# A change to a kernel

A Trainium2 kernel in Tile for eight cores. Each change is traced through the code before it is run; then its result is given, and at the end why.

## The inputs

From the reference program:

~~~python
D_MODEL = 2048
BATCH = 1
SEQ = 512
DEPTH = 1
GRID_W = 64
CTX_LEN = 256
MLA_HEADS = 8
MLA_NOPE = 128
MLA_ROPE = 64
MLA_V = 128
Q_LORA = 512
KV_LORA = 256
ROPE_THETA = 10000.0
Q_BLOCK = 128
ML_HEADS = 4
ML_QK = 128
ML_V = 256
ML_INNER = ML_HEADS * ML_V
ML_CONV = 3
CHUNK = 64
N_GATES = 4 * ML_HEADS
D_FF = 5632
FFN_CONV = 3
MIX_WIDTH = MLA_HEADS * MLA_V + ML_INNER
OFF_CKV = Q_LORA
OFF_KR = Q_LORA + KV_LORA
OFF_U = OFF_KR + MLA_ROPE
OFF_V = OFF_U + ML_INNER
OFF_O = OFF_V + ML_INNER
OFF_G = OFF_O + ML_INNER
IN_COLS = OFF_G + N_GATES
ALPHA = (2.0 * DEPTH) ** 0.25
BETA = (8.0 * DEPTH) ** -0.25
EPS = 1e-6
N_MOD = 6
kernel_name = "hybrid_mla_mlstm_convffn_dit"
~~~

The reference program's inputs, by name, type and shape, before any split over the cores:

~~~text
x: bfloat16 [1, 512, 2048]
c: bfloat16 [1, 2048]
ctx: bfloat16 [1, 256, 2048]
c_ctx: bfloat16 [2048]
w_ada: bfloat16 [1, 2048, 12288]
b_ada: bfloat16 [1, 12288]
w_in: bfloat16 [1, 2048, 3920]
g_q: bfloat16 [1, 512]
w_uq: bfloat16 [1, 512, 1536]
g_kv: bfloat16 [1, 256]
w_ukv: bfloat16 [1, 256, 2048]
ml_conv_w: bfloat16 [1, 3, 1024]
ml_conv_b: bfloat16 [1, 1024]
w_mq: bfloat16 [1, 4, 256, 128]
w_mk: bfloat16 [1, 4, 256, 128]
b_gate: bfloat16 [1, 16]
g_hn: bfloat16 [1, 4, 256]
w_out: bfloat16 [1, 2048, 2048]
ln1_g: bfloat16 [1, 2048]
ln1_b: bfloat16 [1, 2048]
w_up: bfloat16 [1, 2048, 11264]
ffn_conv_w: bfloat16 [1, 3, 5632]
ffn_conv_b: bfloat16 [1, 5632]
w_down: bfloat16 [1, 5632, 2048]
ln2_g: bfloat16 [1, 2048]
ln2_b: bfloat16 [1, 2048]
~~~

## The kernel

This version passes the check below. Parts that the changes do not touch are left out, as marked.

~~~python
from contextlib import ExitStack
import numpy as np
import concourse.bass as bass
import concourse.tile as tile
from concourse import mybir
F32 = mybir.dt.float32
BF = mybir.dt.bfloat16
HF = mybir.dt.float16
ACTF = mybir.ActivationFunctionType
ALU = mybir.AluOpType
AX = mybir.AxisListType
ALL = ("core_a", "core_b", "hbm")
GROUPS = [list(range(8))]
ALPHA = 2.0 ** 0.25
EPS = 1e-6
OFF_U, OFF_V, OFF_O, OFF_G = 832, 1856, 2880, 3904
DFF = 5632
FC = 704
def input_shard_spec():
    return {
        "w_uq": (None, None, ALL),
        "w_ukv": (None, None, ALL),
# ... lines 23 to 42 left out
    tab = np.zeros((128, 3 * 512 + 256), np.float16)
# ... lines 44 to 51 left out
def kernel(tc: tile.TileContext, ins: dict, outs: list) -> None:
    nc = tc.nc
    V, S, P, T, Y = nc.vector, nc.scalar, nc.gpsimd, nc.tensor, nc.sync
    pid = Y.partition_id()
# ... lines 56 to 60 left out
    def bc(ap, shape):
        return ap.broadcast_to(shape)
    es = ExitStack()
    with es:
        pw = es.enter_context(tc.sbuf_pool(name="pw", bufs=1))
        ps = es.enter_context(tc.psum_pool(name="ps", bufs=3))
        def big(name, dt=F32):
            return ps.tile([128, 1024 if dt == F32 else 2048], dt, name=name, tag="b", bufs=2)
        def small(name, dt=F32):
            return ps.tile([128, 512 if dt == F32 else 1024], dt, name=name, tag="s", bufs=4)
        def exchange(name, out, in_, **kw):
            with tc.collective(replica_groups=GROUPS, shared_outs=[out], sems=1, stream=name) as cc:
                inc = cc.remote_dma_broadcast_einops(out, in_, remote_sem=cc.sems[0], **kw)
                cc.wait_inc(cc.sems[0], inc, acquire=[out])
        def gather(name, out, in_):
            exchange(name, out, in_, repeat="R p f -> S p R f")
        def scatter(name, out, in_):
            exchange(name, out, in_, rearrange="R p S f -> S p R f")
        def table_set(name, users):
            ld = S.preload_act_table_set(name)
            tc.keep_in_program_order(ld)
            return ld
        csr = pw.tile([128, 2, 16], BF, name="csr")
        cst = pw.tile([128, 2, 16], F32, name="cst")
        cs = pw.tile([128, 16, 2], HF, name="cs")
        tab = pw.tile([128, 1792], HF, name="tab")
        identf = pw.tile([128, 128], F32, name="identf")
        jf = pw.tile([128, 128], F32, name="jf")
        ntri = pw.tile([128, 2, 128], F32, name="ntri")
        onesf = pw.tile([128, 128], F32, name="onesf")
        idl = pw.tile([128, 128], BF, name="idl")
        idh = pw.tile([128, 128], HF, name="idh")
        ida = pw.tile([128, 128], HF, name="ida")
        onesb = pw.tile([128, 3, 128], HF, name="onesb")
        va = pw.tile([96, 128], BF, name="va")
        vb = pw.tile([128, 128], BF, name="vb")
        ve = pw.tile([10, 128], BF, name="ve")
        VE = pw.tile([128, 10], F32, name="VE")
        VA = pw.tile([128, 96], F32, name="VA")
        VB = pw.tile([128, 128], F32, name="VB")
        wout = pw.tile([128, 2, 2048], BF, name="wout")
        xo = pw.tile([128, 2, 16, 32], HF, name="xo")
        dupm, swpm = tab[:, 1536:1664], tab[:, 1664:1792]
        pbs = ExitStack()
        pb = pbs.enter_context(tc.sbuf_pool(name="pb", bufs=1, side="right"))
        def after(dma, inst):
            tc.add_manual_dep(dma.ins, inst.ins.name, mybir.DependencyInfo(mybir.DependencyClass.Sync, mybir.DependencyReason.DATA), reason="paced load")
        paced = []
        def paced_load(out, in_, dep=None):
            d = Y.dma_start(out=out, in_=in_)
            if dep is not None:
                after(d, dep)
            if len(paced) >= 3:
                after(d, paced[-3])
            paced.append(d)
        order = ExitStack()
        ET = mybir.EngineType
        order.enter_context(tc.manual_schedule(engines={ET.PE, ET.DVE, ET.Activation, ET.SP}))
        lat_off = Y.snap(pid * 128 + (pid // 7) * 2896)
        Y.dma_start(out=csr[:, 0, :], in_=ins["c"][0].rearrange("(p k) -> p k", p=128))
        Y.dma_start(out=csr[:, 1, :], in_=ins["c_ctx"][:].rearrange("(p k) -> p k", p=128))
        S.dma_start(out=va[:], in_=ins["b_ada"][0].rearrange("(r c) -> r c", c=128))
        S.preload_act_table_set("silu_and_others")
        S.dma_start(out=ve[0:3, :], in_=ins["ml_conv_w"][0])
        S.dma_start(out=ve[3:4, :], in_=ins["ml_conv_b"][:])
        S.dma_start(out=ve[4:8, :], in_=ins["g_q"][0].rearrange("(r c) -> r c", c=128))
        S.dma_start(out=ve[8:10, :], in_=ins["g_kv"][0].rearrange("(r c) -> r c", c=128))
        bg16 = pb.tile([128, 16], BF, name="bg16")
        S.dma_start(out=bg16[:], in_=bc(ins["b_gate"][0:1, :], [128, 16]))
        xn = pw.tile([128, 6, 2048], BF, name="xn", tag="A")
        xns = [xn[:, t, :] for t in range(6)]
        def load_x(t):
            src = ins["x"][0, t * 128:(t + 1) * 128, :] if t < 4 else ins["ctx"][0, (t - 4) * 128:(t - 3) * 128, :]
            return Y.dma_start(out=xn[:, t, :], in_=src)
        wada = ins["w_ada"][0].rearrange("(p k) n -> p k n", k=16)
        ada1 = [pw.tile([128, 12, 512], BF, name="ada1", tag="C"), pw.tile([128, 4, 512], BF, name="ada1b", tag="C2")]
        win = ins["w_in"][0].rearrange("(k p) n -> p k n", p=128)
        wz = pw.tile([128, 16, 512], BF, name="wz", tag="D")
        w_lat, w_u, w_o, w_v = (wz[:, :, 128 * i:128 * i + 128] for i in range(4))
        wq_r = pb.tile([128, 4, 192], BF, name="wq_r", tag="t15", bufs=2)
        wkv = pb.tile([128, 2, 256], BF, name="wkv")
        wmq = pb.tile([128, 2, 128], BF, name="wmq")
        wmk = pb.tile([128, 2, 128], BF, name="wmk")
# ... lines 144 to 160 left out
        def diag_select(t, pattern, cm, op, fill, base=0):
            P.affine_select(t, t, pattern=pattern, compare_op=op, fill=fill, base=base, channel_multiplier=cm)
# ... lines 163 to 177 left out
        sel33 = pb.tile([33, 2, 128], F32, name="sel33")
# ... lines 179 to 181 left out
        GP = pb.tile([128, 6, 33], F32, name="GP")
        P.memset(GP[:], 0.0)
        epsT = pb.tile([128, 1], F32, name="epsT")
# ... lines 185 to 188 left out
        ub = pb.tile([128, 772], HF, name="ub", tag="s3", bufs=4)
        V.memset(ub[:], 0.0)
        v1 = pb.tile([128, 6, 130], HF, name="v1")
        V.memset(v1[:, :, 128:130], 1.0)
        xT = pw.tile([128, 16, 768], HF, name="xT", tag="B")
        def trans(t):
            for g in range(2):
                tp = ps.tile([128, 8, 128], BF, name="tp", tag="s", bufs=4)
                for k in range(8):
                    T.transpose(tp[:, k, :], xns[t][:, (8 * g + k) * 128:(8 * g + k + 1) * 128], idl[:])
                if g == 0:
                    S.copy(xT[:, 0:8, t * 128:(t + 1) * 128], tp[:])
                else:
                    V.tensor_copy(xT[:, 8:16, t * 128:(t + 1) * 128], tp[:])
        trans(0)
        tv = ps.tile([128, 1024], BF, name="tv", tag="s", bufs=4)
        T.transpose(tv[:, 0:96], va[:], idl[0:96, 0:96])
        V.tensor_copy(VA[:], tv[:, 0:96])
        tv2 = ps.tile([128, 1024], BF, name="tv2", tag="s", bufs=4)
        T.transpose(tv2[:, 0:10], ve[:], idl[0:10, 0:10])
        V.tensor_copy(VE[:], tv2[:, 0:10])
        mps = [ps.tile([128, 2, 512], F32, name=f"mp{i}", tag="b", bufs=2) for i in range(2)]
# ... lines 211 to 213 left out
        ms = pb.tile([128, 8], F32, name="ms")
        mg = pb.tile([128, 8, 8], F32, name="mg")
# ... lines 216 to 220 left out
        mod1 = pb.tile([128, 32, 2], F32, name="mod1")
# ... lines 222 to 224 left out
        hT = xT
        for h in range(2):
            P.tensor_copy(xo[:, h], xT[:, :, bass.ds(pid_p * 32 + h * 256, 32)])
        def modulate(e, k, a, b, c):
            if e is S:
                S.activation(hT[:, k, a:b], xT[:, k, a:b], ACTF.Identity, scale=mod1[:, 16 + k, c:c + 1], bias=mod1[:, k, c:c + 1])
            else:
                e.tensor_scalar(hT[:, k, a:b], xT[:, k, a:b], mod1[:, 16 + k, c:c + 1], mod1[:, k, c:c + 1], ALU.mult, ALU.add)
# ... lines 233 to 236 left out
        def proj(name, w):
            za, zb = small(name + "a"), small(name + "b")
            for k in range(16):
                T.matmul(za[:], w[:, k, :], hT[:, k, 0:512], start=(k == 0), stop=(k == 15))
            for k in range(16):
                T.matmul(zb[:, 0:256], w[:, k, :], hT[:, k, 512:768], start=(k == 0), stop=(k == 15))
            return za, zb
        a2a = pw.tile([128, 16, 768], BF, name="a2a", tag="A")
        a2b = pw.tile([128, 16, 256], BF, name="a2b", tag="R", bufs=2)
        def load_a2a(h, dep):
            paced_load(a2a[:, 4 * h:4 * h + 4, :], wada[:, 4 * h:4 * h + 4, bass.ds(pid * 1024 + 4096, 768)], dep)
        load_a2a(0, dl[3])
        bg4 = pb.tile([128, 4], F32, name="bg4")
        V.tensor_copy(bg4[:].unsqueeze(2), bg16[:].rearrange("p (g h) -> p g h", h=4)[:, :, bass.ds(mh_v, 1)])
        lat = pb.tile([128, 768], HF, name="lat", tag="t15", bufs=2)
        latg = pw.tile([128, 8, 768], HF, name="latg", tag="X", bufs=2)
        za, zb = proj("zl", w_lat)
        V.tensor_copy(lat[:, 0:512], za[:])
        gather("lat", latg[:, :, 0:512], lat[:, 0:512])
        lat_done = S.copy(lat[:, 512:768], zb[:, 0:256])
        gather("latc", latg[:, :, 512:768], lat[:, 512:768])
        after(Y.dma_start(out=wq_r[:], in_=ins["w_uq"][0].rearrange("(k p) n -> p k n", p=128)), lat_done)
        Y.dma_start(out=wkv[:], in_=ins["w_ukv"][0].rearrange("(k p) n -> p k n", p=128))
        Y.dma_start(out=tab[:], in_=tab_d[:])
        Y.dma_start(out=wmq[:], in_=ins["w_mq"][0, 0].rearrange("(c p) n -> p c n", p=128))
        Y.dma_start(out=wmk[:], in_=ins["w_mk"][0, 0].rearrange("(c p) n -> p c n", p=128))
        load_a2a(1, None)
        paced_load(w_v, win[:, :, bass.ds(pid * 128 + OFF_V, 128)])
        za, zb = proj("zu", w_u)
        S.copy(ub[:, 1:513], za[:])
        ub_done = S.copy(ub[:, 515:771], zb[:, 0:256])
        u1 = pb.tile([128, 770], F32, name="u1", tag="s3", bufs=4)
        us = pb.tile([128, 770], HF, name="us")
        V.tensor_scalar(u1[:], ub[:, 1:771], VE[:, 1:2], VE[:, 3:4], ALU.mult, ALU.add)
        ue = pb.tile([128, 770], F32, name="ue", tag="s3", bufs=4)
        wq = pb.tile([128, 4, 256], HF, name="wq")
        for k in range(4):
            gq = VE[:, 4 + k:5 + k]
            P.tensor_scalar(wq[:, k, 0:192], wq_r[:, k, :], gq, None, ALU.mult)
            sv = wq_r[:, k, 128:192].rearrange("p (g h f) -> p g h f", g=2, h=2)
            dv = wq[:, k, 192:256].rearrange("p (g h f) -> p g h f", g=2, h=2)
            P.tensor_scalar(dv, sv[:, :, ::-1, :], gq, None, ALU.mult)
        wkh = pb.tile([128, 2, 256], HF, name="wkh")
        for k in range(2):
            P.tensor_scalar(wkh[:, k, :], wkv[:, k, :], VE[:, 8 + k:9 + k], None, ALU.mult)
        zo = small("zo")
        def o_proj(b):
            for k in range(16):
                T.matmul(zo[:, b * 128:(b + 1) * 128], hT[:, k, b * 128:(b + 1) * 128], w_o[:, k, :], start=(k == 0), stop=(k == 15))
        o_proj(0)
        zg = small("zg")
        zgv = zg[:, 0:24].rearrange("p (j g) -> p g j", g=4)
        gsel = idh[:, 112:128].rearrange("p (g h) -> p g h", h=4)[:, :, bass.ds(mh_t, 1)].rearrange("p g o -> p (g o)")
        for j, c in enumerate((4, 5, 0, 1, 2, 3)):
            T.matmul(zg[:, 4 * j:4 * j + 4], latg[:, 7, c * 128:(c + 1) * 128], gsel, start=True, stop=True)
        gs = pb.tile([128, 4, 6], F32, name="gs")
# ... lines 293 to 300 left out
        la = pb.tile([128, 2, 6], F32, name="la")
        lf = pb.tile([128, 2, 6], F32, name="lf")
        lc = pb.tile([128, 2, 6], F32, name="lc")
# ... lines 304 to 309 left out
        for d in range(2):
            V.tensor_tensor_scan(lc[:, d, :], onesf[:, 0:6], lf[:, d, :], 0.0, ALU.mult, ALU.add)
        Bp = small("Bp")
        Bv = Bp[:, 0:12].rearrange("p (d j) -> p d j", d=2)
        for d in range(2):
            T.matmul(Bv[:, d, :], ntri[:, d, :], lf[:, d, :], start=True, stop=False)
            T.matmul(Bv[:, d, :], onesf[:], lc[:, d, :], start=False, stop=True)
        sqk = pb.tile([128, 2, 768], HF, name="sqk", tag="s3", bufs=4)
        V.tensor_tensor(sqk[:], latg[:, 4:6, :], latg[:, 4:6, :], ALU.mult)
        V.tensor_scalar(ue[:], ue[:], 1e30, 1.0, ALU.min, ALU.add)
        so = pb.tile([128, 4, 128], HF, name="so")
        sof = so[:].rearrange("p b d -> p (b d)")
        S.activation(ue[:], ue[:], ACTF.Ln)
        ueh = pb.tile([128, 770], HF, name="ueh", tag="t15", bufs=2)
        S.activation(ueh[:], ue[:], ACTF.Exp, scale=-1.0)
        S.copy(sof, zo[:])
        Gn = pb.tile([128, 2, 6], F32, name="Gn")
        V.tensor_tensor(Gn[:], ig, Bv, ALU.subtract)
        gr = small("gr")
        T.matmul(gr[:, 0:6], jf[:], Gn[:, 1, :], start=True, stop=True)
        V.tensor_copy(GP[:, :, 0], Gn[:, 0, :])
        Bs = pb.tile([128, 2, 6], F32, name="Bs")
        V.tensor_copy(Bs[:], Bv)
        V.tensor_copy(GP[:, :, 32], gr[:, 0:6])
        sqq = pb.tile([128, 4, 512], HF, name="sqq", tag="PT")
        V.tensor_tensor(sqq[:], latg[:, 0:4, 0:512], latg[:, 0:4, 0:512], ALU.mult)
        rp = big("rp")
        for j in range(6):
            T.matmul(rp[0:33, j * 128:(j + 1) * 128], GP[:, j, :], identf[:], start=True, stop=True)
        rk = big("rk")
        for a, b in ((0, 512), (512, 768)):
# ... lines 341 to 343 left out
        ug = pw.tile([128, 8, 770], HF, name="ug", tag="X", bufs=2)
# ... lines 345 to 348 left out
        Y.dma_start(out=vb[92:93, :], in_=ins["g_hn"][0])
# ... lines 350 to 353 left out
        Y.dma_start(out=vb[79:82, 0:64], in_=ins["ffn_conv_w"][0, :, 640:704])
        Y.dma_start(out=vb[82:87, :], in_=ins["ffn_conv_b"][0, 0:640].rearrange("(r c) -> r c", c=128))
        Y.dma_start(out=vb[87:88, 0:64], in_=ins["ffn_conv_b"][:, 640:704])
        paced_load(wout[:, 0, :], ins["w_out"][0, bass.ds(pid * 128, 128), :])
        paced_load(wout[:, 1, :], ins["w_out"][0, bass.ds(pid * 128 + 1024, 128), :])
        Mr = pw.tile([128, 768], F32, name="Mr", tag="C2")[0:33]
        V.tensor_tensor_scan(Mr[:], bc(onesf[0:33, 0:1], [33, 768]), rp[0:33, 0:768], 0.0, ALU.mult, ALU.max)
        rkv = pb.tile([128, 768], F32, name="rkv", tag="s3", bufs=4)
        S.activation(rkv[:], rk[:, 0:768], ACTF.Ln, bias=epsT[:, 0:1])
        rkb = pb.tile([128, 768], HF, name="rkb", tag="t15", bufs=2)
        S.activation(rkb[:], rkv[:], ACTF.Exp, scale=-0.5)
        zvs = {}
        def v_mm(c):
            if c % 3 == 0:
                zvs[c // 3] = small("zv")
            zv = zvs[c // 3]
            for k in range(16):
                T.matmul(zv[:, c % 3 * 128:c % 3 * 128 + 128], hT[:, k, c * 128:(c + 1) * 128], w_v[:, k, :], start=(k == 0), stop=(k == 15))
            if c % 3 == 2:
                S.copy(v1[:, c - 2:c + 1, 0:128], zv[:, 0:384].rearrange("p (c d) -> p c d", d=128))
        v_mm(0)
        v_mm(1)
        ckn = pb.tile([128, 2, 768], HF, name="ckn", tag="s3", bufs=4)
        V.tensor_tensor(ckn[:], latg[:, 4:6, :], bc(rkb[:].unsqueeze(1), [128, 2, 768]), ALU.mult)
        Wf = pw.tile([128, 6144], HF, name="Wf", tag="C")
        Wv = Wf[:].rearrange("p (c d t) -> p c d t", c=6, d=2)
        Mn = pb.tile([33, 512], F32, name="Mn", tag="s3", bufs=4)
# ... lines 381 to 384 left out
        def gcol(c, d):
            j = (c + 2) % 6 if d == 0 else 5 - c
            return Gn[:, d, j:j + 1]
        def decay_weights(h):
            b0, hs = 2 * h, h * 256
            Mb = ps.tile([128, 2, 256], F32, name="Mb", tag="s", bufs=4)
            for d in range(2):
                T.matmul(Mb[:, d, :], sel33[:, d, :], Mx[d][:, hs:hs + 256], start=True, stop=True)
            Dt = pb.tile([128, 2, 2, 128], F32, name="Dt", tag="s3", bufs=4)
            for d in range(2):
                gv = Gn[:, 0, 2 + b0:4 + b0] if d == 0 else Gn[:, 1, 4 - b0:6 - b0][:, ::-1]
                V.tensor_tensor(Dt[:, d], Mb[:, d, :].rearrange("p (c t) -> p c t", c=2), bc(gv.unsqueeze(2), [128, 2, 128]), ALU.subtract)
                sg = 1 if d == 0 else -1
                P.affine_select(Dt[:, d], Dt[:, d], pattern=[[0, 2], [sg, 128]], compare_op=ALU.is_ge, fill=1e9, base=0, channel_multiplier=-sg)
            for c in (4, 5):
                for d in range(2):
                    S.activation(Wv[:, c, d, hs:hs + 256], Mb[:, d, :], ACTF.Exp, scale=-1.0, bias=gcol(c, d))
            return Mb, Dt
        def decay_weights_b(h, Mb, Dt):
            b0, hs = 2 * h, h * 256
            for c in range(4):
                d, a, b = (0, 0, 256) if c < b0 else (0, 128, 256) if c == b0 else (1, 0, 128) if c == b0 + 1 else (1, 0, 256)
                S.activation(Wv[:, c, d, hs + a:hs + b], Mb[:, d, a:b], ACTF.Exp, scale=-1.0, bias=gcol(c, d))
            for d in range(2):
                o = b0 * 1152 + d * 512
                dst = Wf[:, o:o + 1152 + 128]
                for i in range(2):
                    S.activation(dst[:, i * 1152:i * 1152 + 128], Dt[:, d, i, :], ACTF.Exp, scale=-1.0)
        def decay_scores(h):
            b0, hs = 2 * h, h * 256
            qks = {}
            for c0 in (4, 0, 2):
                qk = ps.tile([128, 2, 256], F32, name="qk", tag="s", bufs=4)
                for i in range(2):
                    T.matmul(qk[:, i, :], mk[:, (c0 + i) * 128:(c0 + i + 1) * 128], mq[:, hs:hs + 256], start=True, stop=True)
                if c0 == 4:
                    w = Wv[:, 4:6, :, hs:hs + 256]
                    V.tensor_tensor(w, w, bc(qk[:].unsqueeze(2), [128, 2, 2, 256]), ALU.mult)
                elif c0 == b0:
                    for c, d, a, b in ((0, 0, 0, 256), (1, 1, 0, 256), (1, 0, 128, 256), (0, 1, 0, 128)):
                        w = Wv[:, c0 + c, d, hs + a:hs + b]
                        V.tensor_tensor(w, w, qk[:, c, a:b], ALU.mult)
                else:
                    w = Wv[:, c0:c0 + 2, 0 if c0 < b0 else 1, hs:hs + 256]
                    V.tensor_tensor(w, w, qk[:], ALU.mult)
        dw0 = decay_weights(0)
        v_mm(2)
        qpa, qpb = small("qpa"), small("qpb")
        for j, qp in enumerate((qpa, qpb)):
            for k in range(4):
                T.matmul(qp[:], wq[:, k, j * 128:(j + 1) * 128], latg[:, k, 0:512], start=(k == 0), stop=(k == 3))
        qn = pb.tile([128, 512], HF, name="qn")
        qr = pb.tile([128, 512], HF, name="qr")
        V.tensor_copy(qn[:], qpa[:])
        V.tensor_tensor(qr[:], qpb[:], tab[:, 1024:1536], ALU.mult)
        PT = pb.tile([128, 6, 512], HF, name="PT", tag="PT")
        aT = pb.tile([128, 512], HF, name="aT")
        mixT = pb.tile([128, 512], HF, name="mixT")
        hmx = pb.tile([128, 4, 128], F32, name="hmx")
        probs = {}
        def scores(q):
            sp = ps.tile([128, 2, 512], F32, name="sp", tag="b", bufs=2)
            for h in range(2):
                T.matmul(sp[:, h, 0:384], qn[:, q * 128:(q + 1) * 128], kn[:, h * 384:(h + 1) * 384], start=True, stop=False)
                T.matmul(sp[:, h, 0:384], qr[:, q * 128:(q + 1) * 128], kr[:, h * 384:(h + 1) * 384], start=False, stop=True)
            mx = pb.tile([128, 4], F32, name="mx", tag="mx", bufs=4)
            V.tensor_reduce(mx[:, 0:1], sp[:, :, 0:384], AX.XY, ALU.max)
            V.scalar_tensor_tensor(mx[:, 1:2], mx[:, 0:1], -1.0, sc[:, q:q + 1], ALU.mult, ALU.mult)
            pr = pb.tile([128, 768], HF, name="pr", tag="pr", bufs=2)
            S.activation(pr[:].rearrange("p (h n) -> p h n", h=2), sp[:, :, 0:384], ACTF.Exp, scale=sc[:, q:q + 1], bias=mx[:, 1:2], accum_out=mx[:, 2:3])
            probs[q] = (pr, mx)
        def prob_t(q):
            pr, mx = probs[q]
            V.reciprocal(mx[:, 3:4], mx[:, 2:3])
            dg = pb.tile([128, 128], HF, name="dg", tag="dg", bufs=4)
            V.tensor_scalar(dg[:], idh[:], mx[:, 3:4], None, ALU.mult)
            for g in range(2):
                tp = small("ptp")
                for i in range(3):
                    c = 3 * g + i
                    T.matmul(tp[:, i * 128:(i + 1) * 128], pr[:, c * 128:(c + 1) * 128], dg[:], start=True, stop=True)
                dst = PT[:, 3 * g:3 * g + 3, q * 128:(q + 1) * 128]
                srcv = tp[:, 0:384].rearrange("p (c n) -> p c n", c=3)
                if g == 0:
                    V.tensor_copy(dst, srcv)
                else:
                    S.copy(dst, srcv)
        def mla_out(h):
            ap_ = small("ap")
            for c in range(6):
                T.matmul(ap_[:, 0:256], av[:, c, :], PT[:, c, h * 256:(h + 1) * 256], start=(c == 0), stop=(c == 5))
            S.copy(aT[:, h * 256:(h + 1) * 256], ap_[:, 0:256])
        def mlstm_half(h):
            st = pb.tile([128, 2, 2], F32, name="st", tag="st", bufs=2)
            for i in range(2):
                b = 2 * h + i
                npt = ps.tile([128, 2, 256], F32, name="npt", tag="s", bufs=4)
                for d in range(2):
                    cl = [4, 5] + (list(range(0, b + 1)) if d == 0 else list(range(b, 4)))
                    for n, c in enumerate(cl):
                        T.matmul(npt[:, d, 0:129], Wv[:, c, d, b * 128:(b + 1) * 128], v1[:, c, 0:129], start=(n == 0), stop=(n == len(cl) - 1))
                rr = pb.tile([128, 2], F32, name="rr", tag="rr", bufs=2)
                S.activation(rr[:].unsqueeze(2), npt[:, :, 128:129], ACTF.Abs)
                V.tensor_tensor(rr[:], rr[:], ec[:, b, :], ALU.max)
                V.reciprocal(rr[:], rr[:])
                h1 = pb.tile([128, 128], F32, name="h1", tag="h1", bufs=2)
                V.tensor_scalar(h1[:], npt[:, 0, 0:128], rr[:, 0:1], None, ALU.mult)
                V.scalar_tensor_tensor(hmx[:, b, :], npt[:, 1, 0:128], rr[:, 1:2], h1[:], ALU.mult, ALU.add, accum_out=st[:, i, 0:1])
                S.activation(h1[:], hmx[:, b, :], ACTF.Square, accum_out=st[:, i, 1:2])
            sg = pb.tile([128, 8, 4], F32, name="sg", tag="sg", bufs=2)
            gather(f"stat{h}", sg[:], st[:].rearrange("p b s -> p (b s)"))
            return sg
        def head_norm(h, sg):
            pm = pb.tile([128, 2, 2], F32, name="pm", tag="pm", bufs=2)
            mr = pb.tile([128, 3, 2], F32, name="mr", tag="mr", bufs=2)
            V.tensor_tensor(pm[:].rearrange("p b s -> p (b s)").unsqueeze(1), sg[:, bass.ds(mh_v * 2, 1), :], sg[:, bass.ds(mh_v * 2 + 1, 1), :], ALU.add)
            V.tensor_scalar(pm[:], pm[:], 1.0 / 256, None, ALU.mult)
            V.tensor_tensor(mr[:, 0, :], pm[:, :, 0], pm[:, :, 0], ALU.mult)
            V.tensor_tensor(mr[:, 1, :], pm[:, :, 1], mr[:, 0, :], ALU.subtract)
            V.tensor_scalar(mr[:, 1, :], mr[:, 1, :], 0.0, EPS, ALU.max, ALU.add)
            S.activation(mr[:, 1, :], mr[:, 1, :], ACTF.Ln)
            S.activation(mr[:, 2, :], mr[:, 1, :], ACTF.Exp, scale=-0.5)
            tps = small("tps", HF)
            for i in range(2):
                b = 2 * h + i
                hn = pb.tile([128, 128], HF, name="hn", tag="hn", bufs=2)
                first = V.tensor_scalar(hn[:], hmx[:, b, :], pm[:, i, 0:1], mr[:, 2, i:i + 1], ALU.subtract, ALU.mult)
                V.tensor_tensor(hn[:], hn[:], so[:, b, :], ALU.mult)
                T.transpose(tps[:, i * 128:(i + 1) * 128], hn[:], idh[:])
            S.mul(mixT[:, h * 256:(h + 1) * 256], tps[:, 0:256], ghn[:, 0:1])
            return first
        def out_half(h):
            hs = slice(h * 256, (h + 1) * 256)
            snd = pw.tile([128, 2, 8, 8, 32], BF, name=f"snd{h}", tag="X", bufs=2)
            rcv = pw.tile([128, 2, 8, 256], BF, name=f"rcv{h}", tag="R", bufs=2)
            for g in range(8):
                for j in range(2):
                    d = j * 8 + g
                    yp = small("yp")
                    T.matmul(yp[:, 0:256], wout[:, 0, d * 128:(d + 1) * 128], aT[:, hs], start=True, stop=False)
                    T.matmul(yp[:, 0:256], wout[:, 1, d * 128:(d + 1) * 128], mixT[:, hs], start=False, stop=True)
                    src = yp[:, 0:256].rearrange("p (s t) -> p s t", s=8)
                    if j == 0:
                        S.mul(snd[:, j, :, g, :], src, gate1[:, d:d + 1])
                    else:
                        V.tensor_scalar(snd[:, j, :, g, :], src, gate1[:, d:d + 1], None, ALU.mult)
            for j in range(2):
                scatter(f"rs1{h}{j}", rcv[:, j], snd[:, j].rearrange("p s k t -> p s (k t)"))
            return rcv
        pl = es.enter_context(tc.sbuf_pool(name="pl", bufs=1))
        def layer_norm(nm, rcv, resid, n):
            w = 16 * n
            r = small(nm + "r")
            parts = [rcv[:, j] for j in range(2)] if len(rcv.shape) == 4 else [rcv]
            pn = 16 // len(parts)
            for j, part in enumerate(parts):
                o = r[:, j * pn * n:(j + 1) * pn * n]
                T.matmul(o, ida[:], resid[:, j * pn:(j + 1) * pn, :], start=True, stop=False)
                for i in range(8):
                    T.matmul(o, idh[:], part[:, i, :], start=False, stop=(i == 7))
            r16 = pl.tile([128, 16, n], HF, name=nm + "r16", tag="r16", bufs=2)
            sq = pl.tile([128, 16, n], BF, name=nm + "sq", tag="sq", bufs=1)
            rv = r[:, 0:w].rearrange("p (k t) -> p k t", k=16)
            S.copy(r16[:], rv)
            V.tensor_tensor(sq[:], r16[:], r16[:], ALU.mult)
            sp = small(nm + "s")
            for j, src in ((0, r16), (1, sq)):
                for k in range(16):
                    T.matmul(sp[:, j * n:(j + 1) * n], onesb[:, 1, :], src[:, k, :], start=(k == 0), stop=(k == 15))
            m = pl.tile([128, 2, n], F32, name=nm + "m", tag="m", bufs=2)
            mh = pl.tile([128, 2, n], HF, name=nm + "mh", tag="mh", bufs=2)
            V.tensor_copy(mh[:, 0, :], sp[:, 0:n])
            S.activation(m[:, 0, :], sp[:, 0:n], ACTF.Square)
            V.tensor_tensor(m[:, 1, :], sp[:, n:2 * n], m[:, 0, :], ALU.subtract)
            V.tensor_scalar(m[:, 1, :], m[:, 1, :], 0.0, EPS, ALU.max, ALU.add)
            S.activation(m[:, 1, :], m[:, 1, :], ACTF.Ln)
            S.activation(mh[:, 1, :], m[:, 1, :], ACTF.Exp, scale=-0.5)
            V.tensor_tensor(r16[:], r16[:], bc(mh[:, 0:1, :], [128, 16, n]), ALU.subtract)
            V.tensor_tensor(r16[:], r16[:], bc(mh[:, 1:2, :], [128, 16, n]), ALU.mult)
            return r16
        def affine(out, r, g, b, n=32, paired=False):
            if paired:
                ov = out[:].rearrange("p (i s) t -> p s i t", i=2)
            else:
                ov = out[:].rearrange("p (s i) t -> p s i t", i=2)
            rv = r[:].rearrange("p (s i) t -> p s i t", i=2)
            gv = bc(g.rearrange("p (s i) -> p s i", i=2).unsqueeze(3), [128, 8, 2, n])
            bv = bc(b.rearrange("p (s i) -> p s i", i=2).unsqueeze(3), [128, 8, 2, n])
            V.tensor_tensor(ov[:, 0:7], rv[:, 0:7], gv[:, 0:7], ALU.mult)
            for k in (14, 15):
                S.activation(ov[:, 7, k - 14, :], r[:, k, :], ACTF.Identity, scale=g[:, k:k + 1], bias=b[:, k:k + 1])
            V.tensor_tensor(ov[:, 0:7], ov[:, 0:7], bv[:, 0:7], ALU.add)
        x1h = pl.tile([128, 2, 16, 32], HF, name="x1h")
        def ln1_half(h, rcv):
            n1 = layer_norm(f"a{h}", rcv, xo[:, h], 32)
            h2 = pl.tile([128, 16, 32], HF, name="h2", tag="h2", bufs=2)
            affine(h2, n1, lnA[:], lnB[:])
            t1 = pl.tile([128, 16, 32], HF, name="t1", tag="t1", bufs=1)
            P.tensor_tensor(t1[:], n1[:], bc(VB[:, 0:16].unsqueeze(2), [128, 16, 32]), ALU.mult)
            h2g = pw.tile([128, 8, 512], HF, name=f"h2g{h}", tag="X", bufs=2)
            gather(f"ag{h}", h2g[:], h2[:].rearrange("p k t -> p (k t)"))
            P.tensor_tensor(x1h[:, h], t1[:], bc(VB[:, 16:32].unsqueeze(2), [128, 16, 32]), ALU.add)
            return h2g[:].rearrange("p r (k t) -> p r k t", k=16)
        mqk = small("mqk")
        for c in range(2):
            T.matmul(mqk[:], wmq[:, c, :], ug[:, bass.ds(mh_t * 2 + c, 1), 0:512].rearrange("p o n -> p (o n)"), start=(c == 0), stop=(c == 1))
        mq = pb.tile([128, 512], HF, name="mq")
        S.mul(mq[:], mqk[:], 128.0 ** -0.5)
# ... lines 593 to 596 left out
        mk = pb.tile([128, 768], HF, name="mk")
# ... lines 598 to 600 left out
        kpa, kpb = small("kpa"), small("kpb")
        for kp, a, b in ((kpa, 0, 512), (kpb, 512, 768)):
            for k in range(2):
                T.matmul(kp[:, 0:b - a], wkh[:, k, 0:128], ckn[:, k, a:b], start=(k == 0), stop=(k == 1))
        kn = pb.tile([128, 768], HF, name="kn")
        V.tensor_copy(kn[:, 0:512], kpa[:])
        V.tensor_copy(kn[:, 512:768], kpb[:, 0:256])
        av = pb.tile([128, 6, 128], HF, name="av")
        for g in range(2):
            vps = small("vps")
            for i in range(3):
                c = 3 * g + i
                for k in range(2):
                    T.matmul(vps[:, i * 128:(i + 1) * 128], ckn[:, k, c * 128:(c + 1) * 128], wkh[:, k, 128:256], start=(k == 0), stop=(k == 1))
            S.copy(av[:, 3 * g:3 * g + 3, :].rearrange("p c d -> p (c d)"), vps[:, 0:384])
        kr = pb.tile([128, 768], HF, name="kr")
        ka = small("ka")
        T.matmul(ka[:], dupm, latg[:, 6, 0:512], start=True, stop=True)
        kb = small("kb")
        T.matmul(kb[:], swpm, latg[:, 6, 0:512], start=True, stop=True)
        k1 = pb.tile([128, 512], F32, name="k1", tag="s3", bufs=4)
        k2 = pb.tile([128, 512], F32, name="k2", tag="s3", bufs=4)
        V.tensor_tensor(k1[:], ka[:], tab[:, 0:512], ALU.mult)
        V.tensor_tensor(k2[:], kb[:], tab[:, 512:1024], ALU.mult)
        P.tensor_tensor(kr[:, 0:512], k1[:], k2[:], ALU.add)
        kc = small("kc")
        T.matmul(kc[:, 0:256], dupm, latg[:, 6, 512:768], start=True, stop=True)
        V.tensor_copy(kr[:, 512:768], kc[:, 0:256])
        rq = small("rq")
        for t in range(4):
            for k in range(4):
                T.matmul(rq[:, t:t + 1], sqq[:, k, t * 128:(t + 1) * 128], onesb[:, 0, 0:1], start=(k == 0), stop=(k == 3))
        sc = pb.tile([128, 4], F32, name="sc")
        S.activation(sc[:], rq[:, 0:4], ACTF.Ln, scale=1.0 / 512, bias=epsT[:, 0:1])
        S.activation(sc[:], sc[:], ACTF.Exp, scale=-0.5)
        V.tensor_scalar(sc[:], sc[:], 192.0 ** -0.5, None, ALU.mult)
        decay_scores(0)
        for c in range(3, 6):
            v_mm(c)
        ecp = small("ecp")
        ecv = ecp[:, 0:8].rearrange("p (b d) -> p b d", d=2)
        for b in range(4):
            T.matmul(ecv[:, b, :], Mn[:, b * 128:(b + 1) * 128], identf[0:33, 0:33:32], start=True, stop=True)
        ec = pb.tile([128, 4, 2], F32, name="ec")
        V.tensor_tensor(ec[:, :, 0], ecv[:, :, 0], Bs[:, 0, 2:6], ALU.add)
        V.tensor_tensor(ec[:, :, 1], ecv[:, :, 1], Bs[:, 1, 2:6][:, ::-1], ALU.add)
        S.activation(ec[:], ec[:], ACTF.Exp, scale=-1.0)
        scores(0)
        scores(1)
        sg0 = mlstm_half(0)
        tv3 = ps.tile([128, 1024], BF, name="tv3", tag="s", bufs=4)
        T.transpose(tv3[:, 0:128], vb[:], idl[:])
        V.tensor_copy(VB[:], tv3[:, 0:128])
        mp2 = small("mp2")
# ... lines 655 to 658 left out
        ms2 = pb.tile([128, 8], F32, name="ms2")
        mg2 = pb.tile([128, 8, 8], F32, name="mg2")
        ms2_done = V.tensor_copy(ms2[:], mp2[:, 0:8])
        gather("mod2", mg2[:], ms2[:])
        dw1 = decay_weights(1)
        decay_weights_b(1, *dw1)
# ... lines 665 to 667 left out
        scores(2)
        oe = pb.tile([128, 512], F32, name="oe", tag="s3", bufs=4)
        S.activation(oe[:], sof, ACTF.Exp, scale=-1.0)
        V.tensor_scalar(oe[:], oe[:], 1e30, 1.0, ALU.min, ALU.add)
        S.activation(oe[:], oe[:], ACTF.Ln)
        S.activation(sof, oe[:], ACTF.Exp, scale=-1.0)
        decay_scores(1)
        scores(3)
        mod2 = pw.tile([128, 64], F32, name="mod2")
        V.tensor_tensor(mod2[:], mg2[:].rearrange("p r i -> p (r i)"), VA[:, 32:96], ALU.add)
        gate1, gate2 = mod2[:, 0:16], mod2[:, 48:64]
        lnA = pw.tile([128, 16], F32, name="lnA")
        lnB = pw.tile([128, 16], F32, name="lnB")
# ... lines 681 to 684 left out
        ghn = pw.tile([128, 1], F32, name="ghn")
# ... lines 686 to 688 left out
        wg = pw.tile([128, 16, FC], BF, name="wg", tag="B")
        wu = pw.tile([128, 16, FC], BF, name="wu", tag="D")
        wd = pw.tile([128, 6, 2048], BF, name="wd", tag="A")
        def load_up(f0, f1, dep=None):
            for w, off in ((wg, 0), (wu, DFF)):
                for q in range(2):
                    paced_load(w[:, q * 8:q * 8 + 8, f0:f1], wup[:, q * 8:q * 8 + 8, bass.ds(pid * FC + off + f0, f1 - f0)], dep)
                    dep = None
        load_up(0, 256, norm0)
        rcv0 = out_half(0)
        prob_t(2)
        sg1 = mlstm_half(1)
        prob_t(3)
        mla_out(1)
        h2v0 = ln1_half(0, rcv0)
        head_norm(1, sg1)
        rcv1 = out_half(1)
        order.close()
        pe_order = ExitStack()
        pe_order.enter_context(tc.manual_schedule(engines={ET.PE, ET.SP, ET.Activation}))
        pbs.close()
        pe = es.enter_context(tc.sbuf_pool(name="pe", bufs=1, side="right", reuse_waits="tile"))
        wc = pw.tile([128, 16, 128], BF, name="wc", tag="C")
        act = pe.tile([128, 6, 512], BF, name="act")
        P.memset(act[64:128, 5, :], 0.0)
        gb = pe.tile([128, 6, 514], HF, name="gb")
        P.memset(gb[:, :, 0:514:513], 0.0)
        usv = pe.tile([128, 6], F32, name="usv")
        def cv(i, f):
            j = 64 + 5 * i + f if f < 5 else 79 + i
            return j
        load_up(256, 512)
        load_up(512, 704)
        h2v = [h2v0, None]
        V.memset(wd[64:128, 5, :], 0.0)
        for h in range(2):
            for f in range(6):
# ... lines 726 to 740 left out
                c1 = pe.tile([128, 257], F32, name="c1", tag="c1", bufs=2)
# ... lines 742 to 746 left out
                sl = pe.tile([128, 257], F32, name="sl", tag="sl", bufs=2)
# ... lines 748 to 754 left out
                if h == 0 and f == 1:
                    h2v[1] = ln1_half(1, rcv1)
                    V.tensor_copy(wc[:, :, 0:64], wg[:, :, 640:704])
                    V.tensor_copy(wc[:, :, 64:128], wu[:, :, 640:704])
                if h == 0 and f >= 1:
                    q = f - 1
                    paced_load(wd[:, q, :], ins["w_down"][0, q * 128:(q + 1) * 128, :], first_gate)
                    if f == 5:
                        paced_load(wd[0:64, 5, :], ins["w_down"][0, 640:704, :])
        table_set("natural_log_exp_and_others", None)
        class DownPiece:
            def __init__(self, nm, tok, n):
                self.nm, self.tok, self.n = nm, tok, n
                self.snd = pw.tile([128, 8, 16, n], BF, name=f"sd{nm}", tag="X", bufs=2)
                self.rcv = pw.tile([128, 8, 16 * n], BF, name=f"rd{nm}", tag="R", bufs=2)
            def run(self, g0, g1):
                n = self.n
                N = 8 * n
                per = 512 // N
                for g in range(g0, g1):
                    yp = ps.tile([128, per, N], F32, name="fp", tag="s", bufs=4)
# ... lines 776 to 788 left out
        def final_norm(nm, rcv, resid, n):
            n2 = layer_norm(nm, rcv, resid, n)
            ot = pe.tile([128, 16, n], BF, name=nm + "ot", tag="ot", bufs=2)
            affine(ot, n2, VB[:, 32:48], VB[:, 48:64], n, paired=(n == 16))
            return ot
        def emit_out(nm, ot, n, first):
            a = 32 // n
            cols = 512 // a
            fp = ps.tile([128, 1024], BF, name=nm + "fp", tag="s", bufs=4)
# ... lines 798 to 804 left out
            fin = pe.tile([128, cols], BF, name=nm + "fin", tag="fin", bufs=2)
            V.tensor_copy(fin[:, 0:cols // 2], fp[:, 0:cols // 2])
            S.copy(fin[:, cols // 2:cols], fp[:, cols // 2:cols])
            fing = pe.tile([128, 8, cols], BF, name=nm + "fing", tag="fing", bufs=2)
# ... lines 809 to 828 left out
~~~

## The check

Each version is built for the chip and then run in the instruction-level simulator with its race detector on. The run must end, and the outputs must be finite and agree with the reference within bounds. A version can fail by a data race, a semaphore race, a deadlock, NaN or inf, wrong values, a read of memory that it has not written, or a refusal by the build. The simulator fills memory that was never written with NaN and refuses most reads of bytes that still belong to an earlier tile. Tile gives a tile its slot at its first write; tiles of one tag take their slots in the order in which the code first writes them, while other ready work may be reordered; a deadlock over slots is found when the kernel is built.

## Change 1, to the kernel above

~~~diff
--- before.py
+++ after.py
@@ -255,13 +255,13 @@
         gather("lat", latg[:, :, 0:512], lat[:, 0:512])
         lat_done = S.copy(lat[:, 512:768], zb[:, 0:256])
         gather("latc", latg[:, :, 512:768], lat[:, 512:768])
-        after(Y.dma_start(out=wq_r[:], in_=ins["w_uq"][0].rearrange("(k p) n -> p k n", p=128)), lat_done)
+        paced_load(w_v, win[:, :, bass.ds(pid * 128 + OFF_V, 128)], lat_done)
+        Y.dma_start(out=wq_r[:], in_=ins["w_uq"][0].rearrange("(k p) n -> p k n", p=128))
         Y.dma_start(out=wkv[:], in_=ins["w_ukv"][0].rearrange("(k p) n -> p k n", p=128))
         Y.dma_start(out=tab[:], in_=tab_d[:])
         Y.dma_start(out=wmq[:], in_=ins["w_mq"][0, 0].rearrange("(c p) n -> p c n", p=128))
         Y.dma_start(out=wmk[:], in_=ins["w_mk"][0, 0].rearrange("(c p) n -> p c n", p=128))
         load_a2a(1, None)
-        paced_load(w_v, win[:, :, bass.ds(pid * 128 + OFF_V, 128)])
         za, zb = proj("zu", w_u)
         S.copy(ub[:, 1:513], za[:])
         ub_done = S.copy(ub[:, 515:771], zb[:, 0:256])
@@ -279,6 +279,15 @@
         wkh = pb.tile([128, 2, 256], HF, name="wkh")
         for k in range(2):
             P.tensor_scalar(wkh[:, k, :], wkv[:, k, :], VE[:, 8 + k:9 + k], None, ALU.mult)
+        zvs = {}
+        def v_mm(c):
+            if c % 3 == 0:
+                zvs[c // 3] = small("zv")
+            zv = zvs[c // 3]
+            for k in range(16):
+                T.matmul(zv[:, c % 3 * 128:c % 3 * 128 + 128], hT[:, k, c * 128:(c + 1) * 128], w_v[:, k, :], start=(k == 0), stop=(k == 15))
+            if c % 3 == 2:
+                S.copy(v1[:, c - 2:c + 1, 0:128], zv[:, 0:384].rearrange("p (c d) -> p c d", d=128))
         zo = small("zo")
         def o_proj(b):
             for k in range(16):
@@ -314,6 +323,7 @@
         for d in range(2):
             T.matmul(Bv[:, d, :], ntri[:, d, :], lf[:, d, :], start=True, stop=False)
             T.matmul(Bv[:, d, :], onesf[:], lc[:, d, :], start=False, stop=True)
+        v_mm(0)
         sqk = pb.tile([128, 2, 768], HF, name="sqk", tag="s3", bufs=4)
         V.tensor_tensor(sqk[:], latg[:, 4:6, :], latg[:, 4:6, :], ALU.mult)
         V.tensor_scalar(ue[:], ue[:], 1e30, 1.0, ALU.min, ALU.add)
@@ -331,8 +341,7 @@
         Bs = pb.tile([128, 2, 6], F32, name="Bs")
         V.tensor_copy(Bs[:], Bv)
         V.tensor_copy(GP[:, :, 32], gr[:, 0:6])
-        sqq = pb.tile([128, 4, 512], HF, name="sqq", tag="PT")
-        V.tensor_tensor(sqq[:], latg[:, 0:4, 0:512], latg[:, 0:4, 0:512], ALU.mult)
+        v_mm(1)
         rp = big("rp")
         for j in range(6):
             T.matmul(rp[0:33, j * 128:(j + 1) * 128], GP[:, j, :], identf[:], start=True, stop=True)
@@ -362,17 +371,7 @@
         S.activation(rkv[:], rk[:, 0:768], ACTF.Ln, bias=epsT[:, 0:1])
         rkb = pb.tile([128, 768], HF, name="rkb", tag="t15", bufs=2)
         S.activation(rkb[:], rkv[:], ACTF.Exp, scale=-0.5)
-        zvs = {}
-        def v_mm(c):
-            if c % 3 == 0:
-                zvs[c // 3] = small("zv")
-            zv = zvs[c // 3]
-            for k in range(16):
-                T.matmul(zv[:, c % 3 * 128:c % 3 * 128 + 128], hT[:, k, c * 128:(c + 1) * 128], w_v[:, k, :], start=(k == 0), stop=(k == 15))
-            if c % 3 == 2:
-                S.copy(v1[:, c - 2:c + 1, 0:128], zv[:, 0:384].rearrange("p (c d) -> p c d", d=128))
-        v_mm(0)
-        v_mm(1)
+        v_mm(2)
         ckn = pb.tile([128, 2, 768], HF, name="ckn", tag="s3", bufs=4)
         V.tensor_tensor(ckn[:], latg[:, 4:6, :], bc(rkb[:].unsqueeze(1), [128, 2, 768]), ALU.mult)
         Wf = pw.tile([128, 6144], HF, name="Wf", tag="C")
@@ -428,16 +427,8 @@
                     w = Wv[:, c0:c0 + 2, 0 if c0 < b0 else 1, hs:hs + 256]
                     V.tensor_tensor(w, w, qk[:], ALU.mult)
         dw0 = decay_weights(0)
-        v_mm(2)
-        qpa, qpb = small("qpa"), small("qpb")
-        for j, qp in enumerate((qpa, qpb)):
-            for k in range(4):
-                T.matmul(qp[:], wq[:, k, j * 128:(j + 1) * 128], latg[:, k, 0:512], start=(k == 0), stop=(k == 3))
-        qn = pb.tile([128, 512], HF, name="qn")
-        qr = pb.tile([128, 512], HF, name="qr")
-        V.tensor_copy(qn[:], qpa[:])
-        V.tensor_tensor(qr[:], qpb[:], tab[:, 1024:1536], ALU.mult)
-        PT = pb.tile([128, 6, 512], HF, name="PT", tag="PT")
+        for c in range(3, 6):
+            v_mm(c)
         aT = pb.tile([128, 512], HF, name="aT")
         mixT = pb.tile([128, 512], HF, name="mixT")
         hmx = pb.tile([128, 4, 128], F32, name="hmx")
@@ -532,6 +523,7 @@
                 scatter(f"rs1{h}{j}", rcv[:, j], snd[:, j].rearrange("p s k t -> p s (k t)"))
             return rcv
         pl = es.enter_context(tc.sbuf_pool(name="pl", bufs=1))
+        last_r16 = [None]
         def layer_norm(nm, rcv, resid, n):
             w = 16 * n
             r = small(nm + "r")
@@ -545,7 +537,7 @@
             r16 = pl.tile([128, 16, n], HF, name=nm + "r16", tag="r16", bufs=2)
             sq = pl.tile([128, 16, n], BF, name=nm + "sq", tag="sq", bufs=1)
             rv = r[:, 0:w].rearrange("p (k t) -> p k t", k=16)
-            S.copy(r16[:], rv)
+            last_r16[0] = S.copy(r16[:], rv)
             V.tensor_tensor(sq[:], r16[:], r16[:], ALU.mult)
             sp = small(nm + "s")
             for j, src in ((0, r16), (1, sq)):
@@ -585,6 +577,29 @@
             gather(f"ag{h}", h2g[:], h2[:].rearrange("p k t -> p (k t)"))
             P.tensor_tensor(x1h[:, h], t1[:], bc(VB[:, 16:32].unsqueeze(2), [128, 16, 32]), ALU.add)
             return h2g[:].rearrange("p r (k t) -> p r k t", k=16)
+        kr = pb.tile([128, 768], HF, name="kr")
+        ka = small("ka")
+        T.matmul(ka[:], dupm, latg[:, 6, 0:512], start=True, stop=True)
+        kb = small("kb")
+        T.matmul(kb[:], swpm, latg[:, 6, 0:512], start=True, stop=True)
+        k1 = pb.tile([128, 512], F32, name="k1", tag="s3", bufs=4)
+        k2 = pb.tile([128, 768], HF, name="k2", tag="pr", bufs=2)[:, 0:512]
+        V.tensor_tensor(k1[:], ka[:], tab[:, 0:512], ALU.mult)
+        V.tensor_tensor(k2, kb[:], tab[:, 512:1024], ALU.mult)
+        P.tensor_tensor(kr[:, 0:512], k1[:], k2, ALU.add)
+        kc = small("kc")
+        T.matmul(kc[:, 0:256], dupm, latg[:, 6, 512:768], start=True, stop=True)
+        V.tensor_copy(kr[:, 512:768], kc[:, 0:256])
+        qpa, qpb = small("qpa"), small("qpb")
+        for j, qp in enumerate((qpa, qpb)):
+            for k in range(4):
+                T.matmul(qp[:], wq[:, k, j * 128:(j + 1) * 128], latg[:, k, 0:512], start=(k == 0), stop=(k == 3))
+        qn = pb.tile([128, 512], HF, name="qn")
+        qr = pb.tile([128, 512], HF, name="qr")
+        V.tensor_copy(qn[:], qpa[:])
+        V.tensor_tensor(qr[:], qpb[:], tab[:, 1024:1536], ALU.mult)
+        sqq = pb.tile([128, 4, 512], HF, name="sqq", tag="PT")
+        V.tensor_tensor(sqq[:], latg[:, 0:4, 0:512], latg[:, 0:4, 0:512], ALU.mult)
         mqk = small("mqk")
         for c in range(2):
             T.matmul(mqk[:], wmq[:, c, :], ug[:, bass.ds(mh_t * 2 + c, 1), 0:512].rearrange("p o n -> p (o n)"), start=(c == 0), stop=(c == 1))
@@ -603,8 +618,24 @@
             for k in range(2):
                 T.matmul(kp[:, 0:b - a], wkh[:, k, 0:128], ckn[:, k, a:b], start=(k == 0), stop=(k == 1))
         kn = pb.tile([128, 768], HF, name="kn")
-        V.tensor_copy(kn[:, 0:512], kpa[:])
-        V.tensor_copy(kn[:, 512:768], kpb[:, 0:256])
+        S.copy(kn[:, 0:512], kpa[:])
+        S.copy(kn[:, 512:768], kpb[:, 0:256])
+        rq = small("rq")
+        for t in range(4):
+            for k in range(4):
+                T.matmul(rq[:, t:t + 1], sqq[:, k, t * 128:(t + 1) * 128], onesb[:, 0, 0:1], start=(k == 0), stop=(k == 3))
+        sc = pb.tile([128, 4], F32, name="sc")
+        S.activation(sc[:], rq[:, 0:4], ACTF.Ln, scale=1.0 / 512, bias=epsT[:, 0:1])
+        S.activation(sc[:], sc[:], ACTF.Exp, scale=-0.5)
+        V.tensor_scalar(sc[:], sc[:], 192.0 ** -0.5, None, ALU.mult)
+        ecp = small("ecp")
+        ecv = ecp[:, 0:8].rearrange("p (b d) -> p b d", d=2)
+        for b in range(4):
+            T.matmul(ecv[:, b, :], Mn[:, b * 128:(b + 1) * 128], identf[0:33, 0:33:32], start=True, stop=True)
+        ec = pb.tile([128, 4, 2], F32, name="ec")
+        V.tensor_tensor(ec[:, :, 0], ecv[:, :, 0], Bs[:, 0, 2:6], ALU.add)
+        V.tensor_tensor(ec[:, :, 1], ecv[:, :, 1], Bs[:, 1, 2:6][:, ::-1], ALU.add)
+        S.activation(ec[:], ec[:], ACTF.Exp, scale=-1.0)
         av = pb.tile([128, 6, 128], HF, name="av")
         for g in range(2):
             vps = small("vps")
@@ -613,44 +644,16 @@
                 for k in range(2):
                     T.matmul(vps[:, i * 128:(i + 1) * 128], ckn[:, k, c * 128:(c + 1) * 128], wkh[:, k, 128:256], start=(k == 0), stop=(k == 1))
             S.copy(av[:, 3 * g:3 * g + 3, :].rearrange("p c d -> p (c d)"), vps[:, 0:384])
-        kr = pb.tile([128, 768], HF, name="kr")
-        ka = small("ka")
-        T.matmul(ka[:], dupm, latg[:, 6, 0:512], start=True, stop=True)
-        kb = small("kb")
-        T.matmul(kb[:], swpm, latg[:, 6, 0:512], start=True, stop=True)
-        k1 = pb.tile([128, 512], F32, name="k1", tag="s3", bufs=4)
-        k2 = pb.tile([128, 512], F32, name="k2", tag="s3", bufs=4)
-        V.tensor_tensor(k1[:], ka[:], tab[:, 0:512], ALU.mult)
-        V.tensor_tensor(k2[:], kb[:], tab[:, 512:1024], ALU.mult)
-        P.tensor_tensor(kr[:, 0:512], k1[:], k2[:], ALU.add)
-        kc = small("kc")
-        T.matmul(kc[:, 0:256], dupm, latg[:, 6, 512:768], start=True, stop=True)
-        V.tensor_copy(kr[:, 512:768], kc[:, 0:256])
-        rq = small("rq")
-        for t in range(4):
-            for k in range(4):
-                T.matmul(rq[:, t:t + 1], sqq[:, k, t * 128:(t + 1) * 128], onesb[:, 0, 0:1], start=(k == 0), stop=(k == 3))
-        sc = pb.tile([128, 4], F32, name="sc")
-        S.activation(sc[:], rq[:, 0:4], ACTF.Ln, scale=1.0 / 512, bias=epsT[:, 0:1])
-        S.activation(sc[:], sc[:], ACTF.Exp, scale=-0.5)
-        V.tensor_scalar(sc[:], sc[:], 192.0 ** -0.5, None, ALU.mult)
         decay_scores(0)
-        for c in range(3, 6):
-            v_mm(c)
-        ecp = small("ecp")
-        ecv = ecp[:, 0:8].rearrange("p (b d) -> p b d", d=2)
-        for b in range(4):
-            T.matmul(ecv[:, b, :], Mn[:, b * 128:(b + 1) * 128], identf[0:33, 0:33:32], start=True, stop=True)
-        ec = pb.tile([128, 4, 2], F32, name="ec")
-        V.tensor_tensor(ec[:, :, 0], ecv[:, :, 0], Bs[:, 0, 2:6], ALU.add)
-        V.tensor_tensor(ec[:, :, 1], ecv[:, :, 1], Bs[:, 1, 2:6][:, ::-1], ALU.add)
-        S.activation(ec[:], ec[:], ACTF.Exp, scale=-1.0)
-        scores(0)
-        scores(1)
-        sg0 = mlstm_half(0)
+        oe = pb.tile([128, 512], F32, name="oe", tag="s3", bufs=4)
+        S.activation(oe[:], sof, ACTF.Exp, scale=-1.0)
+        V.tensor_scalar(oe[:], oe[:], 1e30, 1.0, ALU.min, ALU.add)
+        S.activation(oe[:], oe[:], ACTF.Ln)
+        S.activation(sof, oe[:], ACTF.Exp, scale=-1.0)
         tv3 = ps.tile([128, 1024], BF, name="tv3", tag="s", bufs=4)
         T.transpose(tv3[:, 0:128], vb[:], idl[:])
         V.tensor_copy(VB[:], tv3[:, 0:128])
+        sg0 = mlstm_half(0)
         mp2 = small("mp2")
         for i in range(8):
             for k in range(16):
@@ -660,19 +663,15 @@
         mg2 = pb.tile([128, 8, 8], F32, name="mg2")
         ms2_done = V.tensor_copy(ms2[:], mp2[:, 0:8])
         gather("mod2", mg2[:], ms2[:])
-        dw1 = decay_weights(1)
-        decay_weights_b(1, *dw1)
+        PT = pb.tile([128, 6, 512], HF, name="PT", tag="PT")
+        scores(0)
+        scores(1)
         prob_t(0)
         prob_t(1)
         mla_out(0)
-        scores(2)
-        oe = pb.tile([128, 512], F32, name="oe", tag="s3", bufs=4)
-        S.activation(oe[:], sof, ACTF.Exp, scale=-1.0)
-        V.tensor_scalar(oe[:], oe[:], 1e30, 1.0, ALU.min, ALU.add)
-        S.activation(oe[:], oe[:], ACTF.Ln)
-        S.activation(sof, oe[:], ACTF.Exp, scale=-1.0)
+        dw1 = decay_weights(1)
+        decay_weights_b(1, *dw1)
         decay_scores(1)
-        scores(3)
         mod2 = pw.tile([128, 64], F32, name="mod2")
         V.tensor_tensor(mod2[:], mg2[:].rearrange("p r i -> p (r i)"), VA[:, 32:96], ALU.add)
         gate1, gate2 = mod2[:, 0:16], mod2[:, 48:64]
@@ -696,16 +695,15 @@
                     dep = None
         load_up(0, 256, norm0)
         rcv0 = out_half(0)
+        sg1 = mlstm_half(1)
+        scores(2)
+        scores(3)
         prob_t(2)
-        sg1 = mlstm_half(1)
         prob_t(3)
         mla_out(1)
         h2v0 = ln1_half(0, rcv0)
         head_norm(1, sg1)
         rcv1 = out_half(1)
-        order.close()
-        pe_order = ExitStack()
-        pe_order.enter_context(tc.manual_schedule(engines={ET.PE, ET.SP, ET.Activation}))
         pbs.close()
         pe = es.enter_context(tc.sbuf_pool(name="pe", bufs=1, side="right", reuse_waits="tile"))
         wc = pw.tile([128, 16, 128], BF, name="wc", tag="C")
@@ -717,8 +715,7 @@
         def cv(i, f):
             j = 64 + 5 * i + f if f < 5 else 79 + i
             return j
-        load_up(256, 512)
-        load_up(512, 704)
+        load_up(256, 512, last_r16[0])
         h2v = [h2v0, None]
         V.memset(wd[64:128, 5, :], 0.0)
         for h in range(2):
@@ -753,7 +750,10 @@
                     V.tensor_tensor(act[0:n, f, 255:256], sl[0:n, 0:1], usv[0:n, f:f + 1], ALU.mult)
                     V.tensor_tensor(act[0:n, f, 256:512], sl[0:n, 1:257], up, ALU.mult)
                 if h == 0 and f == 1:
+                    load_up(512, 704, first_gate)
+                    table_set("natural_log_exp_and_others", None)
                     h2v[1] = ln1_half(1, rcv1)
+                if h == 0 and f == 3:
                     V.tensor_copy(wc[:, :, 0:64], wg[:, :, 640:704])
                     V.tensor_copy(wc[:, :, 64:128], wu[:, :, 640:704])
                 if h == 0 and f >= 1:
@@ -762,6 +762,9 @@
                     if f == 5:
                         paced_load(wd[0:64, 5, :], ins["w_down"][0, 640:704, :])
         table_set("natural_log_exp_and_others", None)
+        order.close()
+        pe_order = ExitStack()
+        pe_order.enter_context(tc.manual_schedule(engines={ET.PE, ET.SP}))
         class DownPiece:
             def __init__(self, nm, tok, n):
                 self.nm, self.tok, self.n = nm, tok, n
~~~

### Trace

1. Hunks in diff order.
 - The `w_v` load moves ahead of `wq_r` and takes the dependency `lat_done`; `wq_r` loses its own.
 - `v_mm` is defined earlier. Chunks 0 and 1 run around the gates, 2 after `rkb`, and 3 to 5 after `decay_weights(0)` (PSUM tag "s", `v1`).
 - `sqq` (tag "PT"), `qpa`/`qpb`, `qn`/`qr` and the `kr` block move to just before `mqk`; `k2` becomes HF in tag "pr".
 - The `kn` copies move to ACT; `rq`/`sc`, `ecp`/`ec`, `oe` and `VB` move up; `PT` is created later.
 - `scores` 0 and 1 go after the `mod2` gather, `decay_weights(1)` after `mla_out(0)`, and `scores` 2 and 3 after `mlstm_half(1)`.
 - `last_r16` paces `load_up(256, 512)`; `load_up(512, 704)` is issued at f == 1; the `wc` copies move to f == 3; a table set is added.
 - `order.close()` moves behind the FFN loop, and the later manual schedule drops Activation.

2. Can the moved `w_v` load lock SP? It waits for `lat_done`, the ACT copy of `zb`. `lat_done` needs `proj("zl", w_lat)`, which reads only the `w_lat` quarter of `wz` and `hT`. None of the loads queued behind it on SP feeds that projection: `wq_r`, `wkv`, `tab`, `wmq`, `wmk`, `load_a2a(1)`. `w_v` is its own quarter, `wz[:, :, 384:512]`, and `v_mm(0)` comes later on PE and reads those bytes, so it gets a wait on the DMA. No cycle.

3. Does `wq_r` suffer without `after`? Its tag "t15" has two slots: `lat`, written by `V.tensor_copy(lat...)`, takes one and `wq_r` the other. `ueh` then needs `lat` (its gathers done) or `wq_r` released, and `rkb` needs one more slot, with `wq_r` last read by the pool-engine `wq` scaling. None of that waits on `rkb`.

4. PSUM tag "s", four slots, early part. Live in order: `za`, `zb` (zu), `zo`, `zg`; `Bp` takes a slot freed by the `ub` copies, and `zv` another. At `gr` the holders are at most `zo`, `Bp`, `zv`. `S.copy(sof, zo)` precedes `gr` in the code, so another slot comes free. `zv` stays open from `v_mm(0)` to `v_mm(2)`; `rp` and `rk` use tag "b". `v_mm(2)` then ends with `S.copy(v1[:, 0:3, ...])`.
 The accumulation groups in `zv` are in sequence: c=0 at columns 0:128, c=1 at 128:256, c=2 at 256:384, each closed before the next opens. A later `start` clears bits of the whole bank but not data, as the Trainium skill's PSUM page states, so the finished columns survive.

5. The critical stretch: `Mb0` is read by `decay_weights_b(0)`, whose call is among the left-out lines after `mqk`. How many "s" tiles pass meanwhile? In the printed lines: `zv` (3..5), `ka`, `kb`, `kc`, `qpa`, `qpb`, `mqk`. With `Mb0` pinned, three slots remain. `zv` is freed by the ACT copy at c = 5, `ka` by the `k1` multiply, `kb` by the `k2` multiply, `kc` by the copy into `kr`, and `qpa`/`qpb` by `qn`/`qr`. At `kc` the slot of `zv` is free; `qpa` and `qpb` take those of `ka` and `kb`; `mqk` takes that of `kc`.
 Would a strict rotation put `kc` on `Mb0`'s slot and lock PE against ACT? A slot comes from whichever is free, not from a fixed rotation, so `kc` need not wait for `Mb0`. No wait leads forward in program order.

6. DVE order over that stretch: `k1`, `k2`, the `kc` copy, `qn`, `qr`, `sqq`. Inputs: `tab` by DMA, `wq` by the pool engine, `latg` by the gathers. All are issued earlier. The left-out lines supply `mk` and the rest of that part; nothing is assumed about their form.

7. Tag "s3", four slots: `ub`, `u1`, `ue`, `sqk`, `rkv`, `ckn`, `Mn`, `Dt0`, `k1`, `oe`, `Dt1`. At `k1` the live ones are `ckn`, `Mn`, `Dt0`; `rkv` ended with the `rkb` activation, so `k1` fits. At `oe`, `ckn` is finished by the `vps` matmuls and `k1` by the pool-engine add. At `Dt1` the `ecv` reads of `Mn` are earlier on PE, and `decay_weights(1)` issues its `Mb` matmuls before the write to `Dt1`. One tile fewer than before.

8. Tag "pr", two slots: `k2`, `pr0`, `pr1`, `pr2`, `pr3`. `k2` is [128, 768] HF, sliced to 512, so the slot size is unchanged. `pr1` needs only one of the earlier holders gone: `k2` is last read by the add into `kr`, which `scores(0)` already needs. `pr2` and `pr3` come after `prob_t(0)` and `prob_t(1)` have read `pr0` and `pr1`. The add takes an F32 and an HF input from SBUF; GpSimd touches no PSUM here. Rounding `k2` to half is of the size of the rounding of `kr` itself.

9. Tag "PT", one slot: `sqq` is written before `rq` reads it; `PT` is first written in `prob_t(0)`, after `rq` on PE. `mx` and `dg` have four slots for four q. `sp` has two "b" slots, and `sp` 2 and 3 follow the exponentials of 0 and 1.

10. Written before read: `mlstm_half(0)` reads `v1` (chunks 0..5 copied), `ec` (moved up) and `Wv` after `decay_scores(0)`. `scores(0)` reads `qn`, `qr`, `kn`, `kr`, `sc`, all earlier. `sof` is finished through `oe` before `head_norm`. `decay_weights_b(1)` writes query columns 256:512 of `Wf` (for c = 2, d = 0, offset 2304 = 2·1024 + 256), which `mlstm_half(0)` does not read; `mlstm_half(1)` follows `decay_scores(1)`.

11. Collectives: `stat0`, `mod2`, `rs1*`, `ag*` have streams named apart; the relative order of `stat0` and `mod2` is unchanged. Buffers keep their tags: `snd0` takes an "X" slot after the last `latg` or `ug` reader, all of which remain before `out_half(0)`.

12. FFN pacing. `last_r16[0]` holds the ACT copy of `ln1_half(0)`, set before `load_up(256, 512, ...)`; it waits on `rcv0`, whose scatters are earlier. f = 0, 1 use columns 0:256; f = 2, 3 use 256:512; f = 4 uses 512:640; `load_up(512, 704, first_gate)` is issued at f == 1. `first_gate` is set in left-out lines, but the unchanged load of `wd` at f == 1 already needs it. Does `wc` come too late? It is written after f = 3 and holds columns 640:704, the last piece (f = 5), so it precedes that use.

13. DVE in program order during the loop: at f == 1 it stops for `ln1_half(1)` and hence `rcv1`, already sent by `out_half(1)`. At f == 3 it stops for the loads of 512:704, gated by a gate earlier than that point. Neither depends on later DVE work. PE and ACT were already ordered there.

14. Tail: ACT may now be reordered. Its functions in the printed tail (copy, Square, Ln, Exp, Identity) follow `table_set` in the code. A data dependency still orders each read. `emit_out` and `run` are partly left out; the verdict does not use their unseen lines.

15. Weighing. No fault was reached. The riskiest new access is `kc` and its neighbours cycling through three "s" slots under the pinned `Mb0`, closed by the `S.copy(v1...)` at c = 5 and the multiplies that free `ka` and `kb`. The residual risk is a slot deadlock there or in the longer DVE ordering. The forecast is a pass.

Verdict before the run: it passes the check (chance of passing: 69 in 100).

### Result

The version passed the check.

## Why change 1 passed

A near version deadlocked:

~~~text
concourse.bass_interp.DeadlockException: Deadlock detected!
Tile rcv1_1541 (needed by I-1607, InstRemoteDMABroadcastHostgenTriggerAnt from kernel.py::72) is waiting for a slot of tag 'R' of pool 'pw' (bufs=2); all of that tag's slots are held by a2b_437, rcv0_1269.
Tile k2_834 (needed by I-836, InstTensorTensor from kernel.py::588) is waiting for a slot of tag 's3' of pool 'pb' (bufs=4); all of that tag's slots are held by Dt_758, Mn_751, ckn_748, k1_833.
Tile qpb_842 (needed by I-847, InstMatmult from kernel.py::596) is waiting for a slot of tag 's' of pool 'ps' (bufs=4); all of that tag's slots are held by Mb_755, kb_831, kc_838, qpa_841.
[cut]
~~~

From that version to this one:

~~~diff
--- before.py
+++ after.py
@@ -584,8 +584,8 @@
         T.matmul(kb[:], swpm, latg[:, 6, 0:512], start=True, stop=True)
         k1 = pb.tile([128, 512], F32, name="k1", tag="s3", bufs=4)
-        k2 = pb.tile([128, 512], F32, name="k2", tag="s3", bufs=4)
+        k2 = pb.tile([128, 768], HF, name="k2", tag="pr", bufs=2)[:, 0:512]
         V.tensor_tensor(k1[:], ka[:], tab[:, 0:512], ALU.mult)
-        V.tensor_tensor(k2[:], kb[:], tab[:, 512:1024], ALU.mult)
-        P.tensor_tensor(kr[:, 0:512], k1[:], k2[:], ALU.add)
+        V.tensor_tensor(k2, kb[:], tab[:, 512:1024], ALU.mult)
+        P.tensor_tensor(kr[:, 0:512], k1[:], k2, ALU.add)
         kc = small("kc")
         T.matmul(kc[:, 0:256], dupm, latg[:, 6, 512:768], start=True, stop=True)
~~~

The tight place is tag "s3" in `pb`, four slots. The `kr` block now stands before the reads that release older "s3" tiles. When `k1` is written, `ckn`, `Mn` and `Dt` are still held, so `k1` takes the last slot. The kernel holds `k2` in `tag="pr", bufs=2`, whose first other user, `pr` in `scores(0)`, comes much later.

The near version put `k2` in "s3". Its message lists that tag as held by `Dt_758`, `Mn_751`, `ckn_748`, `k1_833`. `k1` is released only by the add that also needs `k2`. The `k2` multiply reads `kb`, and the copy of `kc` into `kr` and the `qn` copy stand behind it on DVE, so `kb_831`, `kc_838` and `qpa_841` stay held and `qpb_842` finds no "s" slot. PE then cannot reach the `kpa`/`vps` matmuls that read `ckn`, nor the `ecv` matmuls that read `Mn`. `Dt` and `Mb` wait, likely, for `decay_weights_b(0)`, which is left out. The `rcv1_1541` line is likely a consequence: `a2b_437` still holds its slot.

Before the change the block stood after the `kpa` and `vps` matmuls, whose reads release `ckn`. The rule, from the message: a tile waits while all slots of its tag are held.

On a chip. No chip run of this version is shown, and a pass in the simulator leaves that open.

The trace in hindsight. The forecast was right. Steps 7 and 8 decided it: at `k1` the live "s3" tiles are `ckn`, `Mn`, `Dt0`, and `k2` sits in "pr" with `pr0` its next neighbour. They did not say that with `k1` all four slots are full. Step 15 named the "s" slots under `Mb0` as the riskiest place. The near version's root is "s3"; the "s" shortage appears there too, since the stuck `k2` multiply holds `kb`. Step 5's release of `kb` "by the `k2` multiply" is the link between the two. The result settles step 15's doubt about a slot deadlock for this build. Step 5 placed `decay_weights_b(0)` in left-out lines; the held `Mb_755` and `Dt_758` fit that. Step 12 also leaned on left-out lines, where `first_gate` is set; step 14 kept its unseen lines out of the verdict.

To carry over. When a block moves ahead of the reads that release older tiles of its tag, count the holders at each first write, and check whether the missing slot can be freed only by work queued behind the blocked instruction.
